# A change to a kernel

A Trainium2 kernel in raw Bass. Each change is traced through the code before it is run; then its result is given, and at the end why.

## The inputs

From the reference program:

~~~python
D_MODEL = 1024
BATCH = 1
SEQ = 1024
DEPTH = 2
N_META = 16
CHUNK = 64
NORM_EPS = 1e-6
GLA_HEADS = 4
GLA_DK = D_MODEL // (2 * GLA_HEADS)
GLA_DV = D_MODEL // GLA_HEADS
GLA_GATE_RANK = 16
GLA_GATE_NORMALIZER = 16.0
GLA_QK = GLA_HEADS * GLA_DK
GLA_V = GLA_HEADS * GLA_DV
GLA_IN = 2 * GLA_QK + 2 * GLA_V + GLA_GATE_RANK
GDN_HEADS = 8
GDN_DK = D_MODEL // GDN_HEADS
GDN_DV = 2 * GDN_DK
GDN_QK = GDN_HEADS * GDN_DK
GDN_V = GDN_HEADS * GDN_DV
GDN_IN = 2 * GDN_QK + 2 * GDN_V + 2 * GDN_HEADS
CONV_WIDTH = 4
N_GLA = (DEPTH + 1) // 2
N_GDN = DEPTH // 2
kernel_name = 'hybrid_gla_gdn_meta'
_drawn_inputs = setup_inputs
def setup_inputs(seed: int = 0) -> dict:
    key = jax.random.key(seed)
    ks = jax.random.split(key, 20)
    f32 = jnp.float32
    def nrm(k, shape, scale):
        return jax.random.normal(k, shape, f32) * scale
    x = nrm(ks[0], (BATCH, SEQ, D_MODEL), 1.0)
    meta_tokens = nrm(ks[1], (N_META, D_MODEL), 1.0)
    gla_norm = 1.0 + nrm(ks[2], (N_GLA, D_MODEL), 0.02)
    gla_w_in = nrm(ks[3], (N_GLA, D_MODEL, GLA_IN), D_MODEL ** -0.5)
    gla_w_gk = nrm(ks[4], (N_GLA, GLA_GATE_RANK, GLA_QK), GLA_GATE_RANK ** -0.5)
    gla_b_gk = nrm(ks[5], (N_GLA, GLA_QK), 0.02)
    gla_head_norm = 1.0 + nrm(ks[6], (N_GLA, GLA_DV), 0.02)
    gla_w_out = nrm(ks[7], (N_GLA, GLA_V, D_MODEL), GLA_V ** -0.5)
    gdn_norm = 1.0 + nrm(ks[8], (N_GDN, D_MODEL), 0.02)
    gdn_w_in = nrm(ks[9], (N_GDN, D_MODEL, GDN_IN), D_MODEL ** -0.5)
    gdn_conv_w = nrm(ks[10], (N_GDN, CONV_WIDTH, 2 * GDN_QK + GDN_V), CONV_WIDTH ** -0.5)
    a_init = jax.random.uniform(ks[11], (N_GDN, GDN_HEADS), f32, 1.0, 16.0)
    gdn_a_log = jnp.log(a_init)
    dt = jnp.exp(jax.random.uniform(ks[12], (N_GDN, GDN_HEADS), f32, math.log(1e-3), math.log(1e-1)))
    gdn_dt_bias = dt + jnp.log(-jnp.expm1(-dt))
    gdn_head_norm = 1.0 + nrm(ks[13], (N_GDN, GDN_DV), 0.02)
    gdn_w_out = nrm(ks[14], (N_GDN, GDN_V, D_MODEL), GDN_V ** -0.5)
    final_norm = 1.0 + nrm(ks[15], (D_MODEL,), 0.02)
    return {'x': x, 'meta_tokens': meta_tokens,
            'gla_norm': gla_norm, 'gla_w_in': gla_w_in, 'gla_w_gk': gla_w_gk, 'gla_b_gk': gla_b_gk,
            'gla_head_norm': gla_head_norm, 'gla_w_out': gla_w_out,
            'gdn_norm': gdn_norm, 'gdn_w_in': gdn_w_in, 'gdn_conv_w': gdn_conv_w, 'gdn_a_log': gdn_a_log,
            'gdn_dt_bias': gdn_dt_bias, 'gdn_head_norm': gdn_head_norm, 'gdn_w_out': gdn_w_out,
            'final_norm': final_norm}
def setup_inputs(seed=0):
    import zlib
    import numpy as np
    out = dict(_drawn_inputs(seed))
    spreads = {}
    factors = {'gla_b_gk': 8.0,
     'gla_head_norm': 4.598,
     'gdn_norm': 4.056,
     'gdn_head_norm': 5.749,
     'final_norm': 2.866}
    for name, (base, spread) in spreads.items():
        noise = np.random.default_rng([zlib.crc32(name.encode()), seed]).standard_normal(out[name].shape)
        drawn = base * np.exp(spread * noise) if base else spread * noise
        out[name] = jnp.asarray(drawn.astype(out[name].dtype))
    for name, factor in factors.items():
        out[name] = (out[name] * factor).astype(out[name].dtype)
    return out
~~~

## The kernel

This version passes the check below. Parts that the changes do not touch are left out, as marked.

~~~python
from contextlib import ExitStack
import math
import numpy as np
import concourse.bass as bass
from concourse import mybir
from concourse.alu_op_type import AluOpType as ALU
F32 = mybir.dt.float32
F32R = mybir.dt.float32r
I32 = mybir.dt.int32
ACT = mybir.ActivationFunctionType
AX = mybir.AxisListType
P = 128
D = 1024
KT = D // P
SEQ = 1024
NMETA = 16
# ... lines 17 to 23 left out
GH, GDK, GDV = 4, 128, 256
GRANK = 16
GQK, GV = GH * GDK, GH * GDV
NH, NDK, NDV = 8, 128, 256
NQK, NV = NH * NDK, NH * NDV
HP = NH // 2
# ... lines 30 to 54 left out
def wait(eng, sem, value):
    if isinstance(value, int) and value <= 0:
        return
    eng.wait_ge(sem, value)
# ... lines 59 to 69 left out
def gla_in(nc, S, T, x, meta, norm_w, w_in, w_gk, b_gk, head_norm):
    wv = w_in.rearrange("(k p) n -> p k n", p=P)
    ZW = 512
    NG = 2 * GV // ZW
    NX, NST, NR = 4, 6, KT
# ... lines 75 to 78 left out
    with ExitStack() as ctx:
        def sb(name, shape, dt=F32):
            return ctx.enter_context(nc.sbuf_tensor("ai_" + name, shape, dt))
        st = sb("st", [P, NST, ZW])
# ... lines 83 to 88 left out
        before, behind = (sb(n, [P, GH, NC2]) for n in ("fq", "fk"))
# ... lines 90 to 94 left out
        ss = [sb(f"ss{j}", [P, 1]) for j in range(NX)]
        rs = [sb(f"rs{j}", [P, 1]) for j in range(NX)]
        X = [Eb[:, :, :].rearrange("p h n -> p (h n)")[:, j * D:(j + 1) * D] for j in range(NX)]
        emb = Enb[:, :, :].rearrange("p h n -> p (h n)")
        hn = [emb[:, j * D:(j + 1) * D] for j in range(2)]
        junk, nw = emb[:, 2 * D:3 * D], emb[:, 3 * D:4 * D]
# ... lines 101 to 109 left out
        bank = [ctx.enter_context(nc.psum_tensor(f"ai_p{b}", [P, ZW], F32)) for b in range(8)]
# ... lines 111 to 650 left out
def split_w_out(nc, S, T, tag, w_out, whi, wlo, stage):
# ... lines 652 to 658 left out
    def hi(act, ks):
        for k in ks:
            act.wait_ge(S(f"{tag}_w_in{k % NS}"), 16 * (k // NS + 1))
            act.activation(whi[:, k, :], stage[k % NS], ACT.Copy).then_inc(S(f"{tag}_whi"), 1)
# ... lines 663 to 669 left out
def gla_scan(nc, S, T, w_out, x, meta, next_norm):
    with ExitStack() as ctx:
        def sb(name, shape, dt=F32):
            return ctx.enter_context(nc.sbuf_tensor(name, shape, dt))
        def ps(name, shape):
            return ctx.enter_context(nc.psum_tensor(name, shape, F32))
# ... lines 676 to 683 left out
        St = sb("as_s", [P, GH, GDV])
        decs = sb("as_dec", [P, GH, 1])
        at = sb("as_at", [P, GH, P])
        og = sb("as_og", [P, GH, GDV])
        oT_hi = sb("as_othi", [P, KT, P], F32R)
        oT_lo = sb("as_otlo", [P, KT, P], F32R)
        hn = sb("as_hn", [P, D])
        junk = sb("as_junk", [P, GDV])
        nw = sb("as_nw", [P, D])
        sums = sb("as_ss", [P, 2 * GH + 2])
        ss, rs = sums[:, 0:GH], sums[:, GH:2 * GH]
# ... lines 695 to 700 left out
        bank = [pT, pA]
# ... lines 702 to 706 left out
        def _(sp):
# ... lines 708 to 742 left out
            sp.dma_start(nw[:, :], bc(next_norm, [P, D])).then_inc(S("as_nw_in"), 16)
# ... lines 744 to 752 left out
        def _(pe):
# ... lines 754 to 776 left out
            def scan(s, has2):
# ... lines 778 to 787 left out
                for h in range(GH):
                    mm = pe.matmul(pO[:, h, :], qk[s.j][:, h, 2, :], St[:, h, :], start=(h % 2 == 0), stop=False,
                              skip_group_check=True)
                mm.then_inc(S("as_inter"), 1)
                wait(pe, S("as_at"), s.t + 1)
                for h in range(GH):
                    mm = pe.matmul(pO[:, h, :], at[:, h, :], v[s.j][:, h, :], start=False, stop=True,
                                   skip_group_check=True)
# ... lines 796 to 845 left out
        def _(dve):
            dve.memset(at[:, :, :], 0.0).then_inc(S("as_init"), 1)
# ... lines 848 to 909 left out
        def _(act):
# ... lines 911 to 918 left out
            def squares2(s):
# ... lines 920 to 922 left out
                act.activation(hn[:, :], hres[s.j][:, :], ACT.Square, accum_out=ss2[:, :]).then_inc(S("as_ss2"), 1)
# ... lines 924 to 944 left out
        def _(pool):
            pool.memset(St[:, :, :], 0.0).then_inc(S("as_zero"), 1)
# ... lines 947 to 969 left out
NCH = SEQ // C
# ... lines 971 to 986 left out
def blocks(flat, stride, size, s):
    x = 2 * s * (stride + 1)
    v = flat[:, 0:size // (2 * s) * x].rearrange("p (m x) -> p m x", x=x)
    def at(first):
        return v[:, :, first:first + s * stride].rearrange("p m (a c) -> p m a c", c=stride)[:, :, :, 0:s]
    return at(0), at(s), at(s * stride + s), at(s * stride)
def invert(dve, sem, flat, stride, size, ct, tt, tmp):
    step = 0
    s = 2
    while 2 * s <= size:
        A, X, Cb, _ = blocks(flat, stride, size, s)
# ... lines 998 to 1068 left out
class Arena:
    def __init__(self, nc, base):
        self.nc, self.base, self.made = nc, base, 0
    def at(self, offset, shape, dt=F32):
        self.made += 1
        return self.nc.alloc_sbuf_tensor_at(f"gdn{self.made}", shape, dt, offset=self.base + 4 * offset)
    def row(self, offset):
        def take(shape, dt=F32):
            at = row.end
            row.end = at + -(-math.prod(shape[1:]) // 8) * 8
            return self.at(at, shape, dt)
        row = Tensors()
        row.end, row.take = offset, take
        return row
FRONT, LATE, ARENA = 4192, 21360, 33976
def gdn_in(S, T, A, bank, w_in, a_log, dt_bias, conv_w):
# ... lines 1085 to 1088 left out
    ZW = 512
    NZ = NV // ZW
    TT = SEQ // P
    G3 = NZ - 1
    F = Tensors()
    if True:
# ... lines 1095 to 1102 stand in the diff
        xs = late.take([P, CONV - 1 + L])
        cv = late.take([P, L])
        tok = [late.take([P, NT, P]) for j in range(2)]
        assert late.end <= ARENA
        z_last = [[A.at(x_at + (2 * n + e) * ZW, [P, ZW], dt_)[:, :] for n in range(KT // 2)]
# ... lines 1108 to 1122 left out
        junk = sb([P, 4, P])
# ... lines 1124 to 1139 left out
        m_rows = m_sc[:, 0:NMETA * NMETA].rearrange("p (j i) -> p j i", i=NMETA)
# ... lines 1141 to 1147 left out
        def z_stored(eng, k):
            if k < G3 * TT:
                eng.wait_ge(S(f"ni_z_out{k % 4}"), 16 * (k // 4 + 1))
            else:
                eng.wait_ge(S(f"ni_zl_out{k % 2}"), 16 * ((k - G3 * TT) // 2 + 1))
# ... lines 1153 to 1169 left out
        def sync(sp, ahead):
            def load(n):
                wait(sp, S("ni_whi"), n - 1)
                wait(sp, S("ni_wlo"), n - 1)
                sp.dma_start(st[n % 2][:, :, :], wv[:, :, col(n):col(n) + P]).then_inc(S(f"ni_w_in{n % 2}"), 16)
            def load_z(p_):
# ... lines 1176 to 1179 left out
                elif p_ < NZ * KT - 4:
                    sp.wait_ge(S("ni_zhi"), p_ - 3)
                    sp.wait_ge(S("ni_zlo"), p_ - 3)
# ... lines 1183 to 1185 left out
            def load_gate():
                sp.wait_ge(S("ni_st1_zero"), 1)
                sp.dma_start(st[1][:, :, 0:NH], wv[:, :, c_gate:c_gate + NH]).then_inc(S("ni_gw_in"), 16)
# ... lines 1189 to 1254 left out
            def load_scores():
# ... lines 1256 to 1260 left out
                sp.dma_start(m_rows, T.gdn_scm).then_inc(S("ni_scm_in"), 16)
                sp.wait_ge(S("ni_qss_out"), 16)
                sp.dma_start(ln[:, 1, :], T.gdn_qss).then_inc(S("ni_qss_in"), 16)
            def store_decays():
# ... lines 1265 to 1271 left out
                sp.dma_start(T.decb[:, :, :], bc(T.gdn_dec.rearrange("(o h c) -> o h c", o=1, c=NCH), [P, NH, NCH]))\
                  .then_inc(S("ni_dec_in"), 16)
                for p in range(2):
                    for hp in range(HP):
                        h = 2 * hp + value_half(hp, p)
                        sp.dma_start(T.kd2m[p * C:p * C + NMETA, hp:hp + 1],
                                     T.gdn_kdm[h].rearrange("(j o) -> j o", o=1)).then_inc(S("ni_dec_in"), 16)
# ... lines 1279 to 1287 left out
            for p_ in range(6, NZ * KT - 4):
                load_z(p_)
                if p_ % KT == 3 and KT < p_ < G3 * KT:
                    for t in range(TT):
                        store_z(sp, (p_ // KT - 1) * TT + t)
# ... lines 1293 to 1297 left out
                        load_z(q)
                if p_ == KT + 5:
                    for j in range(2):
# ... lines 1301 to 1311 stand in the diff
            sp.dma_start(T.gdn_z[t * P:(t + 1) * P, :].rearrange("t (p x) -> t p x", p=2)[:, :, grp * NDV:(grp + 1) * NDV],
                         zs[z_slot(k)].rearrange("t (p x) -> t p x", p=2))\
              .then_inc(S(f"ni_z_out{k % 4}" if k < G3 * TT else f"ni_zl_out{k % 2}"), 16)
        def tensor(pe):
            def token_tiles(bank, src, b):
                for c in range(4):
                    s = NMETA + (4 * b + c) * P
                    mm = pe.transpose(bank[:, c, :], src[:, s:s + P], T.eye)
# ... lines 1320 to 1457 left out
        def z_ready(pe, p_):
            pe.wait_ge(S("ni_zhi"), p_ + 1)
            pe.wait_ge(S("ni_zlo"), p_ + 1)
        def z_product(pe, p_, t, e):
# ... lines 1462 to 1465 left out
            if kt == KT - 1 and e == 2:
                mm.then_inc(S("ni_zdone"), 1)
# ... lines 1468 to 1484 left out
        def z_used(eng, p_):
            if p_ % KT == KT - 1:
                eng.wait_ge(S("ni_zdone"), (p_ // KT + 1) * TT)
            else:
                eng.wait_ge(S("ni_zmm"), p_ // KT * (KT - 1) + p_ % KT + 1)
        def scalar(act):
            def split_hi(n):
# ... lines 1492 to 1496 left out
                act.activation(hi[n % 2][:, :, :], st[n % 2][:, :, :], ACT.Copy).then_inc(S("ni_whi"), 1)
            def z_hi(p_):
                if p_ >= NZ * KT - 4:
                    act.wait_ge(S(f"ni_zl_in{p_ % 4}"), 16)
                else:
                    act.wait_ge(S(f"ni_z_in{p_ % 4}"), 16 * (p_ // 4 + 1))
                if p_ < 4:
                    act.wait_ge(S("ni_mm"), NIN - 1 + p_ // 2)
                elif p_ < NZ * KT - 4:
                    z_used(act, p_ - 4)
                act.activation(z_half(hi, p_), z_half(st, p_), ACT.Copy).then_inc(S("ni_zhi"), 1)
# ... lines 1508 to 1526 left out
            def scores_out(h, b):
                act.wait_ge(S("ni_sct"), 3 * h + b + 1)
                if b < 2:
                    wait(act, S(f"ni_sc_out{b}"), 32 * h)
                    act.activation(stg[b], (trA, trB)[b][:, :, :], ACT.Copy).then_inc(S("ni_sce"), 1)
                else:
                    act.activation(stgm[:, h, :], trA[0:NMETA, 0, 0:NMETA], ACT.Copy).then_inc(S("ni_sce"), 1)
# ... lines 1534 to 1569 left out
            def window(n):
# ... lines 1571 to 1592 left out
                if n == v_tile(0):
                    act.wait_ge(S("ni_sst"), 1)
                    act.activation(sst[:, :], trA[0:NH * TT, 0, :], ACT.Copy).then_inc(S("ni_sse"), 1)
# ... lines 1596 to 1602 left out
            z_hi(2)
            silu(NIN - 1)
            for p_ in range(G3 * KT):
                z_hi(p_ + 3)
                if p_ % KT == KT - 1 and p_ // KT < G3 - 1:
# ... lines 1608 to 1621 stand in the diff
                act.wait_ge(S("ni_vtr"), 3 * (NV // P))
            elif k < G3 * TT:
                z_stored(act, k - 4)
            elif k < G3 * TT + 2:
                z_stored(act, G3 * TT - 4 + z_slot(k))
            else:
                z_stored(act, k - 2)
            act.activation(zs[z_slot(k)], z_bank(k), ACT.Silu).then_inc(S("ni_zev"), 1)
        def gpsimd(pool):
            def split_lo(n):
                pool.wait_ge(S("ni_whi"), n + 1)
                pool.tensor_tensor(lo[n % 2][:, :, :], st[n % 2][:, :, :], hi[n % 2][:, :, :].bitcast(F32),
                                   ALU.subtract).then_inc(S("ni_wlo"), 1)
            def z_lo(p_):
                pool.wait_ge(S("ni_zhi"), p_ + 1)
                pool.tensor_tensor(z_half(lo, p_), z_half(st, p_), z_half(hi, p_).bitcast(F32),
                                   ALU.subtract).then_inc(S("ni_zlo"), 1)
            pool.memset(st[1][:, :, :], 0.0).then_inc(S("ni_st1_zero"), 1)
# ... lines 1640 to 1647 left out
        def vector(dve):
# ... lines 1649 to 1672 left out
            def gate_logs():
# ... lines 1674 to 1683 left out
                dve.tensor_tensor(ax, mx, ax, ALU.subtract).then_inc(S("ni_abs"), 1)
# ... lines 1685 to 1695 left out
            def distances():
# ... lines 1697 to 1707 left out
                dve.tensor_tensor(m_drows, bc(m_g[:, 0, :].rearrange("p (j o) -> p j o", o=1), form),
                                  bc(m_g[:, 0:1, :], form), ALU.subtract).then_inc(S("ni_dd"), 1)
# ... lines 1710 to 1718 left out
            def exponents():
# ... lines 1720 to 1727 left out
                for w, src in enumerate((0, 1, 0)):
                    dve.tensor_tensor(ex[:, w, :], gs[:, 0, :], ln[:, src, :], ALU.subtract).then_inc(S("ni_expo"), 1)
                dve.wait_ge(S("ni_last"), 2)
                dve.tensor_tensor(kd[:, 1, :], kd[:, 0, :], ln[:, 0, :], ALU.subtract).then_inc(S("ni_expo"), 1)
                dve.tensor_tensor(kd[:, 0, :], kd[:, 0, :], ln[:, 0, :], ALU.subtract).then_inc(S("ni_expo"), 1)
                dve.tensor_tensor(m_kd[:, :], m_kd[:, :], m_ln[:, :], ALU.subtract).then_inc(S("ni_expo"), 1)
# ... lines 1734 to 1748 left out
            def systems():
# ... lines 1750 to 1779 left out
                dve.tensor_tensor(m_rows, m_rows, m_drows, ALU.mult).then_inc(S("ni_msys"), 1)
# ... lines 1781 to 1846 left out
        F.sync, F.tensor, F.scalar, F.gpsimd, F.vector = sync, tensor, scalar, gpsimd, vector
        F.store_z, F.z_stored, F.z_out, F.z_last_group, F.tiles = store_z, z_stored, z_out, z_last_group, G3 * TT
# ... lines 1849 to 1855 left out
def gdn_scan(S, T, A, bank, F, w_out, head_norm, out_norm, out):
    KO = NV // P
    R = [slice(0, C), slice(C, P)]
    RM = [slice(0, NMETA), slice(C, C + NMETA)]
    TT = SEQ // P
    B = Tensors()
    if True:
        ahead, behind = A.row(0), A.row(0)
        kq = [ahead.take([P, NH, 2, C]) for n in range(2)]
        ek = ahead.take([P, NH, 2, C])
        v = ahead.take([P, HP, NDV])
        um = ahead.take([P, HP, NMETA])
        hnw = ahead.take([P, KO])
        ss = ahead.take([P, HP])
# ... lines 1870 to 1903 stand in the diff
        def on_pool(kk):
            return kk % 2 == 0 and kk > 0
        def lo_made(eng, kk):
            if on_pool(kk):
# ... lines 1908 to 1914 stand in the diff
        pT = [p56[:, b, :].rearrange("p (x c) -> p x c", c=C) for b in range(2)]
        def tokens(eng, dst, src, row, n, rows, sem):
            for p in range(2):
                eng.dma_start(dst[rows[p], :, :].rearrange("t h d -> t (h d)"),
                              src[row:row + n, p * (NV // 2):(p + 1) * (NV // 2)]).then_inc(sem, 16)
        def sync_ahead(sp):
            for m in range(2):
                sp.dma_start(kq[m][:, :, :, :], T.gdn_kq[m]).then_inc(S(f"ns_in_kq{m}"), 16)
# ... lines 1923 to 1926 left out
        def sync(sp):
            def load_kq(m):
                wait(sp, S("ns_x"), m - 1)
                sp.dma_start(kq[m % 2][:, :, :, :], T.gdn_kq[m]).then_inc(S(f"ns_in_kq{m % 2}"), 16)
            def load_ek(m):
                wait(sp, S("ns_kqd"), m)
                sp.dma_start(ek[:, :, :, :].rearrange("q h w x -> q (h w x)"),
                             bc(T.gdn_ek[m:m + 1].rearrange("c h x -> c (h x)"), [P, NH * 2 * C])).then_inc(S("ns_in_ek"), 16)
            def load_ua(m):
                wait(sp, S("ns_o"), m - 1)
                if m == 1:
                    sp.wait_ge(S("ns_mds"), 2)
                for p in range(2):
                    src = T.gdn_ua.rearrange("(h p c) j x -> p c j h x", p=2, c=NCH)[:, m]
                    sp.dma_start(ua[m % 2][R[p], 0:2, :, :].rearrange("j h w x -> j h (w x)"), src[p, :, 0:2])\
                      .then_inc(S(f"ns_in_ua{m % 2}"), 16)
                    sp.dma_start(ua[m % 2][R[p], 2:4, 0, :], src[p, :, 2:4, 0:C]).then_inc(S(f"ns_in_ua{m % 2}"), 16)
                    sp.dma_start(ua[m % 2][R[p], 2:4, 1, :], src[1 - p, :, 2:4, C:2 * C])\
                      .then_inc(S(f"ns_in_ua{m % 2}"), 16)
            def keys(dst, row, n, rows, sem):
# ... lines 1947 to 1952 left out
            def load_v(m):
                wait(sp, S("ns_v"), m)
                tokens(sp, v, T.gdn_v, NMETA + m * C, C, R, S("ns_in_v"))
# ... lines 1956 to 1963 left out
            def load_meta():
                for p in range(2):
                    sp.dma_start(um[RM[p], :, :], T.gdn_uam.rearrange("(h p) j i -> p j h i", p=2)[p])\
                      .then_inc(S("ns_in_m"), 16)
# ... lines 1968 to 1980 stand in the diff
                    if 1 <= m < NCH - 2:
# ... lines 1982 to 2005 stand in the diff
                if m % 2 and m >= 5:
# ... lines 2007 to 2019 stand in the diff
                tokens(sp, og[m], T.gdn_z, m * C, C, R[::-1], S(f"ns_in_z{m}"))
            for m in range(NCH):
                chunk(m)
# ... lines 2023 to 2027 left out
        def tensor(pe):
# ... lines 2029 to 2036 left out
            def out_project(t):
# ... lines 2038 to 2040 left out
                if t == 0:
                    pe.wait_ge(S("ni_zev"), F.tiles + TT)
                for kk in range(KO):
                    whi, wlo = w_row(kk)
                    if t == 0:
                        pe.wait_ge(S("ns_whi"), kk + 1)
                        lo_made(pe, kk)
                    for e, (o, w_) in enumerate(((oT_hi, whi), (oT_hi, wlo), (oT_lo, whi))):
                        i = 3 * kk + e
                        for half in range(2):
                            mm = pe.matmul(pY[half], o[:, kk, :], w_[:, half * 512:half * 512 + 512],
                                           start=(i == 0), stop=(i == n - 1))
                            if i == n - 1:
# ... lines 2054 to 2060 stand in the diff
                        for d in range(2):
                            i0 = (a * 2 + d) * 2
                            mm = pe.transpose(pT[b][:, i0:i0 + 2, :], og[m % 2][:, 2 * b + a, d * P:(d + 1) * P], T.eye)
                    mm.then_inc(S("ns_oT"), 1)
            def meta(fill):
# ... lines 2066 to 2072 stand in the diff
                pe.wait_ge(S("ns_mkd"), 2)
                pe.wait_ge(S("ns_mvn"), 2)
                for rnd in range(2):
                    if rnd:
                        pe.wait_ge(S("ns_su"), 4)
                    for a in range(2):
                        for p in range(2):
                            hp = 2 * rnd + a
                            mm = pe.matmul(pS[p][:, a, :], ktm[RM[p], hp, :], vn[RM[p], hp, :], start=True, stop=True)
                    mm.then_inc(S("ns_mds"), 1)
                    fill(8)
            def plan(m):
                if m < 2:
                    return ((14, 8, 0, 12, 28), (8, 10, 0, 14, 24))[m]
                if m < 4:
                    return ((0, 6, 6, 6, 12), (10, 12, 6, 14, 24))[m - 2]
                return ((0, 8, 4, 8, 28), (8, 8, 4, 8, 20))[m % 2]
            def chunk(m, fill):
                j = m % 2
# ... lines 2092 to 2117 stand in the diff
                if m == NCH - 1:
                    fill(after_s + rest)
                    outputs(m - 1)
# ... lines 2121 to 2124 left out
                for rnd in range(2):
                    if rnd:
                        pe.wait_ge(S("ns_su"), 8 * m + 12)
                    for a in range(2):
                        for p in range(2):
                            hp = 2 * rnd + a
# ... lines 2131 to 2150 left out
        def scalar(act):
            def load_z(m):
                wait(act, S("ns_oT"), 2 * (m - 1))
                if m % 2 == 0:
                    F.z_stored(act, F.tiles + m // 2)
                tokens(act, og[m % 2], T.gdn_z, m * C, C, R[::-1], S(f"ns_in_z{m % 2}"))
            def high(m):
                half = m % 2
                for b in range(2):
                    act.wait_ge(S("ns_oT"), 2 * m + b + 1)
                    act.activation(oT_hi[:, 8 * b:8 * b + 8, half * C:half * C + C], pT[b], ACT.Copy)\
                       .then_inc(S("ns_othi"), 1)
                if m + 2 < NCH:
                    load_z(m + 2)
# ... lines 2165 to 2186 stand in the diff
                t, j = m // 2, m % 2
                others(m, 0)
                if j == 0 and m >= 2:
                    high(m - 1)
                act.wait_ge(S("ns_v"), m + 1)
                if m:
# ... lines 2193 to 2217 stand in the diff
            high(NCH - 1)
            norm2(TT - 2)
            norm2(TT - 1)
        def vector(dve):
            def lo(m):
                half = m % 2
                for b in range(2):
                    dve.wait_ge(S("ns_othi"), 2 * m + b + 1)
                    dve.tensor_tensor(oT_lo[:, 8 * b:8 * b + 8, half * C:half * C + C], pT[b],
                                      oT_hi[:, 8 * b:8 * b + 8, half * C:half * C + C].bitcast(F32), ALU.subtract)\
# ... lines 2228 to 2238 left out
            def split_low(kk):
                dve.wait_ge(S("ns_whi"), kk + 1)
                k = w_index(kk)
# ... lines 2242 to 2248 stand in the diff
            def chunk(m):
# ... lines 2250 to 2258 stand in the diff
                    final((m - 5) // 2)
                dve.wait_ge(S("ns_v"), m + 1)
                if m:
# ... lines 2262 to 2268 stand in the diff
                    for a in range(2):
                        for p in range(2):
                            hd = 2 * (2 * rnd + a) + value_half(2 * rnd + a, p)
                            dve.scalar_tensor_tensor(St[:, hd, :], St[:, hd, :], T.decb[:, hd, m:m + 1], pS[p][:, a, :],
                                                     ALU.mult, ALU.add).then_inc(S("ns_su"), 1)
                dve.wait_ge(S("ns_rs"), 2 * m + 2)
# ... lines 2275 to 2293 stand in the diff
                    for p in range(2):
                        hd = 2 * (2 * rnd + a) + value_half(2 * rnd + a, p)
                        dve.tensor_copy(St[:, hd, :], pS[p][:, a, :]).then_inc(S("ns_su"), 1)
            dve.wait_ge(S("ns_in_hnw"), 16)
            for m in range(NCH):
                chunk(m)
            lo(NCH - 1)
# ... lines 2301 to 2304 left out
        def gpsimd(pool):
            def decayed(m):
                pool.wait_ge(S(f"ns_in_kq{m % 2}"), 16 * (m // 2 + 1))
                pool.wait_ge(S("ns_in_ek"), 16 * m + 16)
                pool.tensor_tensor(kq[m % 2][:, :, :, :], kq[m % 2][:, :, :, :], ek[:, :, :, :], ALU.mult)\
                    .then_inc(S("ns_kqd"), 1)
            def weighed(m):
                pool.wait_ge(S(f"ns_in_kt{m % 2}"), 32 * (m // 2 + 1))
                pool.tensor_tensor(kt[m % 2][:, :, :], kt[m % 2][:, :, :], bc(T.kd2[:, :, m:m + 1], [P, HP, NDK]),
# ... lines 2314 to 2319 left out
            def norm2(t):
                pool.wait_ge(S("ns_ss2"), t + 1)
                rsqrt(ss2, D, t, "ns_rs2")
# ... lines 2323 to 2329 stand in the diff
                if m + 2 < NCH:
                    weighed(m + 1)
                for kk in SPLITS.get(m, ()):
                    split_low(kk)
            def split_low(kk):
# ... lines 2335 to 2349 stand in the diff
            norm2(TT - 2)
            norm2(TT - 1)
        B.ahead, B.sync, B.tensor, B.scalar, B.gpsimd, B.vector = sync_ahead, sync, tensor, scalar, gpsimd, vector
    return B
def gdn(nc, S, T, w_in, a_log, dt_bias, conv_w, w_out, head_norm, out_norm, out):
    base = -(-nc.sbuf_base // 32) * 32
    with nc.sbuf_tensor("gdn", [P, ARENA + 8], F32), nc.psum_tensor("gdn_banks", [P, 8, 512], F32) as bank, \
            nc.Block() as block:
        A = Arena(nc, base)
        F = gdn_in(S, T, A, bank, w_in, a_log, dt_bias, conv_w)
# ... lines 2360 to 2380 left out
def build(nc, a, out):
    T = Tensors()
    with ExitStack() as ctx:
        S = Sems(nc)
        def sb(name, shape, dt=F32, where=ctx):
            return where.enter_context(nc.sbuf_tensor(name, shape, dt))
        def dram(name, shape):
            return nc.dram_tensor(name, shape, F32).ap()
        T.k_dram, T.starts_dram = a["k"], a["starts"]
        T.gla_qk = dram("gla_qk", [GH, 3, P, TP])
        T.gla_kx = dram("gla_kx", [GH, P, NT, C])
        T.gla_ko = dram("gla_ko", [TP, GQK])
        T.gla_v = dram("gla_v", [TP, GV])
        T.gla_z = dram("gla_z", [TP, GV])
        T.h1 = dram("h1", [TP, D])
        T.gdn_kq = dram("gdn_kq", [NCH, P, NH, 2, C])
        T.gdn_k = dram("gdn_k", [L, NQK])
        T.gdn_v = dram("gdn_v", [L, NV])
        T.gdn_z = dram("gdn_z", [SEQ, NV])
        T.gdn_gb = dram("gdn_gb", [2, NH * NCH, C])
        T.gdn_gbm = dram("gdn_gbm", [NH, 2, NMETA])
        T.gdn_sc = dram("gdn_sc", [P, C, 2 * C])
        T.gdn_scm = dram("gdn_scm", [NH, NMETA, NMETA])
        T.gdn_qss = dram("gdn_qss", [NH * SEQ // C, C])
        T.gdn_ua = dram("gdn_ua", [P, C, 2 * C])
        T.gdn_uam = dram("gdn_uam", [NH, NMETA, NMETA])
        T.gdn_ek = dram("gdn_ek", [NCH, NH, 2 * C])
        T.gdn_dec = dram("gdn_dec", [P])
        T.gdn_kdm = dram("gdn_kdm", [NH, NMETA])
        T.k = sb("consts", [P, K_END])
        T.eye = T.k[:, K_EYE:K_EYE + P]
        T.causal = T.k[:, K_CAUSAL:K_CAUSAL + P].rearrange("p (o c) -> p o c", o=1)
        T.minus_half = sb("minus_half", [P, 1])
# ... lines 2414 to 2421 left out
        T.pe_carrier = lambda: nc.tensor.ldweights(zero_w[:, :], tile_position=(0, 0))
        T.dve_carrier = lambda: nc.vector.tensor_copy(spare[0][:, 0:1], spare[0][:, 1:2])
        T.pool_carrier = lambda: nc.gpsimd.tensor_tensor(spare[1][:, 0:1], spare[1][:, 1:2], spare[1][:, 1:2], ALU.add)
        T.cw = sb("conv_taps", [P, CONV, (2 * NQK + NV) // P])
        T.kd2 = sb("gdn_kd2", [P, HP, NCH])
        T.kd2m = sb("gdn_kd2m", [P, HP])
        T.decb = sb("gdn_decb", [P, NH, NCH])
# ... lines 2429 to 2464 left out
~~~

## The check

Each version is built for the chip and then run in the instruction-level simulator with its race detector on. The run must end, and the outputs must be finite and agree with the reference within bounds. A version can fail by a data race, a semaphore race, a deadlock, NaN or inf, wrong values, a read of memory that it has not written, or a refusal by the build. The simulator fills memory that was never written with NaN and refuses most reads of bytes that still belong to an earlier tile.

## Change 1, to the kernel above

~~~diff
--- before.py
+++ after.py
@@ -1095,8 +1095,8 @@
         early, late = A.row(FRONT), A.row(LATE)
         def sb(shape, dt=F32):
             return early.take(shape, dt)
+        st = [late.take([P, KT, P]) for j in range(2)]
         vT = [late.take([P, L]) for j in range(2)]
-        st = [late.take([P, KT, P]) for j in range(2)]
         hi = [late.take([P, KT, P], F32R) for j in range(2)]
         lo = [late.take([P, KT, P], F32R) for j in range(2)]
         x_at = late.end
@@ -1301,11 +1301,10 @@
                         sp.wait_ge(S(f"ni_kq_out{j}"), 16 * NH)
                     sp.wait_ge(S("ni_ek_out"), 16 * NH)
                     ahead(sp)
+            sp.wait_ge(S("ni_dec_in"), 16 + 16 * NH)
             sp.wait_ge(S("ni_u"), 4)
+            sp.dma_start(T.gdn_uam, m_rows).then_inc(S("ni_uam_out"), 16)
             sp.dma_start(T.gdn_ua, sc[:, 0:2 * C * C].rearrange("p (j x) -> p j x", x=2 * C)).then_inc(S("ni_ua_out"), 16)
-            sp.dma_start(T.gdn_uam, m_rows).then_inc(S("ni_ua_out"), 16)
-            sp.wait_ge(S("ni_ua_out"), 32)
-            sp.wait_ge(S("ni_dec_in"), 16 + 16 * NH)
         def store_z(sp, k):
             sp.wait_ge(S("ni_zev"), k + 1)
             grp, t = k // TT, k % TT
@@ -1608,14 +1607,11 @@
                     for t in range(TT):
                         z_out(act, p_ // KT * TT + t)
             k = (G3 - 1) * TT
-            z_out(act, k)
-            z_out(act, k + 1)
-            for n in range(5):
-                z_hi(G3 * KT + 3 + n)
-                z_out(act, k + 2 + n)
-            z_out(act, k + 7)
-            z_out(act, k + 8)
-            z_out(act, k + 9)
+            for n in range(TT + 2):
+                if 2 <= n < 7:
+                    z_hi(G3 * KT + 1 + n)
+                z_out(act, k + n)
+                store_z(act, k + n)
         def z_out(act, k):
             act.wait_ge(S("ni_zdone"), k + 1)
             if k < 4:
@@ -1870,34 +1866,33 @@
         ss2 = ahead.take([P, 1])
         assert ahead.end <= FRONT
         behind.end = ahead.end
+        St = behind.take([P, NH, NDV])
+        oT_hi = behind.take([P, KO, P], F32R)
+        oT_lo = behind.take([P, KO, P], F32R)
+        og = [behind.take([P, HP, NDV]) for n in range(2)]
+        vn = behind.take([P, HP, NDV])
         kt = [behind.take([P, HP, NDK]) for n in range(2)]
         ua = [behind.take([P, HP, 2, C]) for n in range(2)]
         h = [behind.take([P, D]) for n in range(2)]
-        St = behind.take([P, NH, NDV])
-        vn = behind.take([P, HP, NDV])
-        oT_hi = behind.take([P, KO, P], F32R)
-        oT_lo = behind.take([P, KO, P], F32R)
-        og = [behind.take([P, HP, NDV]) for n in range(2)]
-        first_row = behind.end
-        junk_early = A.at(first_row + 2 * D, [P, 2 * HP, P])
-        assert first_row + 3 * D <= LATE
         junk = T.hn_hi_f32[:, :, D:TP]
         nw = T.hn_lo_f32[:, :, D:TP]
-        places = [first_row + 2 * D * n for n in range(KO - KT)]
+        EARLY = 2
+        first_row = behind.end
+        places = [first_row + 2 * D * n for n in (0, 1, 4, 5, 6, 7, 2, 3)]
         rows_hi = [A.at(at, [P, D], F32R) for at in places]
         rows_lo = [A.at(at + D, [P, D], F32R) for at in places]
         rows_raw = [A.at(at + D, [P, D]) for at in places]
         vm = h[1][:, :].rearrange("p (h x) -> p h x", x=NDV)
         ktm = ua[1][:, :, :, :].rearrange("p h w c -> p h (w c)")
         def w_row(kk):
-            if 1 <= kk <= KT:
-                return T.hn_hi[:, kk - 1, 0:D], T.hn_lo[:, kk - 1, 0:D]
-            n = kk - KT if kk else 0
+            if EARLY <= kk < EARLY + KT:
+                return T.hn_hi[:, kk - EARLY, 0:D], T.hn_lo[:, kk - EARLY, 0:D]
+            n = kk if kk < EARLY else kk - KT
             return rows_hi[n][:, :], rows_lo[n][:, :]
         def w_raw(kk):
-            if 1 <= kk <= KT:
-                return T.hn_lo_f32[:, kk - 1, 0:D]
-            return rows_raw[kk - KT if kk else 0][:, :]
+            if EARLY <= kk < EARLY + KT:
+                return T.hn_lo_f32[:, kk - EARLY, 0:D]
+            return rows_raw[kk if kk < EARLY else kk - KT][:, :]
         assert first_row + 2 * D * (KO - KT) <= ARENA
         def w_index(kk):
             return (2 * (kk // 4) + 1 - kk % 2) * 2 + kk // 2 % 2
@@ -1908,7 +1903,7 @@
                 eng.wait_ge(S("ns_wlo_p"), kk // 2)
             else:
                 eng.wait_ge(S("ns_wlo"), 1 if kk == 0 else (kk + 1) // 2 + 1)
-        pX = [bank[:, 2 * p:2 * p + 2, :].rearrange("p a (b v) -> p (a b) v", v=NDV) for p in range(2)]
+        pK, pQ = (bank[:, 2 * p:2 * p + 2, :].rearrange("p a (b v) -> p (a b) v", v=NDV) for p in range(2))
         p56 = bank[:, 4:6, :]
         pY = [bank[:, 6 + n, :] for n in range(2)]
         pS = [p56[:, p, :].rearrange("p (h v) -> p h v", v=NDV) for p in range(2)]
@@ -1968,13 +1963,11 @@
                 tokens(sp, vm, T.gdn_v, 0, NMETA, RM, S("ns_in_m"))
                 keys(ktm, 0, NMETA, RM, S("ns_in_m"))
             def load_w(kk):
-                if kk >= KT:
-                    sp.wait_ge(S("ns_whi"), kk - KT + 1)
-                    lo_made(sp, kk - KT)
-                if kk > KT:
-                    sp.wait_ge(S("ns_ss"), 16)
                 sp.dma_start(w_raw(kk), w_out[w_index(kk) * P:(w_index(kk) + 1) * P, :])\
-                  .then_inc(S(f"ns_w_in{kk % KT}"), 16)
+                  .then_inc(S(f"ns_w_in{kk // 2}"), 16)
+            def load_rows(*rows):
+                for kk in rows:
+                    load_w(kk)
             def chunk(m):
                 if m + 1 < NCH:
                     load_ua(m + 1)
@@ -1982,24 +1975,22 @@
                         load_kt(m + 1)
                 if m + 2 < NCH:
                     load_kq(m + 2)
-                if m + 1 < NCH:
-                    if m + 1 > 0:
-                        load_ek(m + 1)
-                    load_v(m + 1)
-                if m == 0:
-                    for t in range(2, 4):
-                        F.store_z(sp, F.tiles + t)
-                if m == 1:
-                    for t in range(4, TT):
-                        F.store_z(sp, F.tiles + t)
-                    sp.wait_ge(S("ni_zdone"), F.tiles + TT)
-                    for kk in range(1, KT):
-                        load_w(kk)
+                    load_ek(m + 2)
                 if m == 2:
+                    load_rows(6, 7, 8)
+                if m == 3:
                     for k in range(F.tiles + TT - 2, F.tiles + TT):
                         F.z_stored(sp, k)
-                    for kk in range(KT, KO):
-                        load_w(kk)
+                    load_rows(12, 13)
+                if m + 1 < NCH:
+                    load_v(m + 1)
+                if m == 1:
+                    sp.wait_ge(S("ni_zdone"), F.tiles + TT)
+                    load_rows(2, 3, 4, 5)
+                if m == 2:
+                    load_rows(9, 10, 11)
+                if m == 3:
+                    load_rows(14, 15)
                     load_h(0)
                     load_h(1)
                     sp.dma_start(nw, bc(out_norm.rearrange("o (a b) -> o a b", b=P), [P, KT, P])).then_inc(S("ns_in_nw"), 16)
@@ -2007,13 +1998,16 @@
                     store_out((m - 5) // 2)
                 if m % 2 == 0 and m >= 6:
                     next_h((m - 6) // 2)
+            sp.wait_ge(S("ni_uam_out"), 16)
             load_meta()
-            load_ua(0)
             load_kt(0)
             load_kt(1)
-            load_w(0)
-            for k in range(F.tiles - TT, F.tiles + 2):
-                F.store_z(sp, k)
+            load_ek(1)
+            sp.wait_ge(S("ni_ua_out"), 16)
+            load_ua(0)
+            for n in range(2):
+                sp.wait_ge(S(("ni_zhi", "ni_zlo")[n]), KT * F.tiles // TT + 4)
+            load_rows(0, 1)
             for k in range(F.tiles - 4, F.tiles + 1):
                 F.z_stored(sp, k)
             for m in range(2):
@@ -2054,7 +2048,7 @@
                                 mm.then_inc(S("ns_y"), 1)
                             yield
             def outputs(m):
-                pe.wait_ge(S("ns_og"), 8 * m + 8)
+                pe.wait_ge(S("ns_og"), HP * (m + 1))
                 wait(pe, S("ns_otlo"), 2 * m)
                 for b in range(2):
                     for a in range(2):
@@ -2066,7 +2060,7 @@
                 pe.wait_ge(S("ni_zev"), F.tiles + 2)
                 pe.wait_ge(S("ns_in_m"), 96)
                 for hp, p, q in pairs():
-                    mm = pe.matmul(pX[q][RM[q], hp, :], um[RM[p], hp, :], vm[RM[p], hp, :], start=(hp % 2 == 0),
+                    mm = pe.matmul(pK[RM[q], hp, :], um[RM[p], hp, :], vm[RM[p], hp, :], start=(hp % 2 == 0),
                                    stop=True, skip_group_check=True)
                 mm.then_inc(S("ns_mv"), 1)
                 fill(10)
@@ -2092,26 +2086,28 @@
                 after_x, after_v, after_o, after_s, rest = plan(m)
                 pe.wait_ge(S("ns_kqd"), m + 1)
                 pe.wait_ge(S("ns_su"), 8 * m + 8)
-                wait(pe, S("ns_og"), 8 * m)
+                wait(pe, S("ns_og"), HP * m)
                 for hp, p, q in pairs():
                     hd = 2 * hp + p
-                    mm = pe.matmul(pX[p][:, hp, :], kq[m % 2][:, hd, :, :].rearrange("p w c -> p (w c)"), St[:, hd, :],
-                                   start=(hp % 2 == 0), stop=False, skip_group_check=True)
+                    pe.matmul(pK[R[p], hp, :], kq[m % 2][:, hd, p, :], St[:, hd, :], start=(hp % 2 == 0), stop=True,
+                              skip_group_check=True)
+                    mm = pe.matmul(pQ[R[1 - p], hp, :], kq[m % 2][:, hd, 1 - p, :], St[:, hd, :], start=(hp % 2 == 0),
+                                   stop=False, skip_group_check=True)
                 mm.then_inc(S("ns_x"), 1)
                 if j == 0 and m >= 2:
                     outputs(m - 1)
                 fill(after_x)
                 pe.wait_ge(S(f"ns_in_ua{m % 2}"), 96 * (m // 2 + 1))
-                pe.wait_ge(S("ns_r"), 2 * m + 2)
+                pe.wait_ge(S("ns_r"), m + 1)
                 for hp, p, q in quarters():
-                    mm = pe.matmul(pX[q][R[q], hp, :], ua[m % 2][R[p], hp, 0, :], v[R[p], hp, :],
+                    mm = pe.matmul(pK[R[q], hp, :], ua[m % 2][R[p], hp, 0, :], v[R[p], hp, :],
                                    start=(hp % 2 == 0), stop=True, skip_group_check=True)
                 mm.then_inc(S("ns_v"), 1)
                 fill(after_v)
                 pe.wait_ge(S("ns_vn0"), m + 1)
                 pe.wait_ge(S("ns_vn1"), m + 1)
                 for hp, p, q in quarters():
-                    mm = pe.matmul(pX[p][R[1 - p], hp, :], ua[m % 2][R[q], hp, 1, :], vn[R[q], hp, :], start=False,
+                    mm = pe.matmul(pQ[R[1 - p], hp, :], ua[m % 2][R[q], hp, 1, :], vn[R[q], hp, :], start=False,
                                    stop=True, skip_group_check=True)
                 mm.then_inc(S("ns_o"), 1)
                 fill(after_o)
@@ -2165,22 +2161,24 @@
             def norm2(t):
                 act.wait_ge(S("ns_yd"), 2 * t + 2)
                 wait(act, S("ns_final"), t)
-                wait(act, S("ns_ss"), 8 * min(2 * t + 4, NCH))
+                wait(act, S("ns_ss"), HP * min(2 * t + 4, NCH))
                 act.activation(junk, h[t % 2].rearrange("p (a b) -> p a b", b=P), ACT.Square,
                                accum_out=ss2[:, :]).then_inc(S("ns_ss2"), 1)
             def split(kk):
-                act.wait_ge(S(f"ns_w_in{kk % KT}"), 16 * (kk // KT + 1))
+                act.wait_ge(S(f"ns_w_in{kk // 2}"), 32)
                 k = w_index(kk)
                 raw = w_raw(kk)
                 act.activation(w_row(kk)[0], raw, ACT.Copy, scale=hnw[:, k:k + 1]).then_inc(S("ns_whi"), 1)
                 if on_pool(kk):
                     act.wait_ge(S("ns_whi"), kk + 1)
                     act.activation(raw, raw, ACT.Copy, scale=hnw[:, k:k + 1]).then_inc(S("ns_wsc"), 1)
-            SPLITS = {(0, 0): (0,), (2, 0): (1, 2, 3), (2, 1): (4, 5, 6, 7), (3, 0): (8, 9, 10, 11), (3, 1): (12, 13, 14, 15)}
-            Z_OUT = {(0, 1): (2, 3), (1, 0): (4, 5), (2, 0): (6, 7)}
+            SPLITS = {(0, 1): (0, 1), (2, 1): (2, 3), (2, 2): (4, 5), (3, 0): (6, 7), (3, 1): (8, 9),
+                      (3, 2): (10, 11, 12, 13, 14, 15)}
+            Z_OUT = {(0, 0): (2, 3), (1, 0): (4, 5), (2, 0): (6, 7)}
             def others(m, place):
                 for t in Z_OUT.get((m, place), ()):
                     F.z_out(act, F.tiles + t)
+                    F.store_z(act, F.tiles + t)
                 for kk in SPLITS.get((m, place), ()):
                     split(kk)
             def chunk(m):
@@ -2193,25 +2191,23 @@
                     act.wait_ge(S("ns_ds"), 2 * m)
                 else:
                     act.wait_ge(S("ns_mds"), 2)
-                act.activation(vn[R[0], :, :], pX[0][R[0], :, :], ACT.Copy).then_inc(S("ns_vn0"), 1)
+                act.activation(vn[:, 0:2, :], pK[:, 0:2, :], ACT.Copy).then_inc(S("ns_vn0"), 1)
                 others(m, 1)
                 if j == 0 and m >= 4:
                     norm2(t - 2)
                 act.wait_ge(S("ns_o"), m + 1)
-                wait(act, S("ns_ss"), 8 * m)
+                wait(act, S("ns_ss"), HP * m)
                 wait(act, S("ns_ss2"), t - 1)
-                wait(act, S("ns_og"), 8 * m)
-                scrap = junk_early if m < 2 else junk
+                wait(act, S("ns_og"), HP * m)
                 for hp in range(HP):
-                    for p in range(2):
-                        r = R[1 - p]
-                        act.activation(scrap[r, 2 * hp:2 * hp + 2, :], pX[p][r, hp, :].rearrange("p (a b) -> p a b", b=P),
-                                       ACT.Square, accum_out=ss[r, hp:hp + 1]).then_inc(S("ns_ss"), 1)
+                    act.activation(pK[:, hp, :], pQ[:, hp, :], ACT.Square, accum_out=ss[:, hp:hp + 1])\
+                       .then_inc(S("ns_ss"), 1)
+                others(m, 2)
                 if j:
                     high(m - 1)
-            act.wait_ge(S("ni_ua_out"), 32)
+            act.wait_ge(S("ni_ua_out"), 16)
             act.wait_ge(S("ns_mv"), 1)
-            act.activation(vn[RM[0], :, :], pX[0][RM[0], :, :], ACT.Copy).then_inc(S("ns_mvn"), 1)
+            act.activation(vn[RM[0], :, :], pK[RM[0], :, :], ACT.Copy).then_inc(S("ns_mvn"), 1)
             act.wait_ge(S("ns_in_hnw"), 16)
             for m in range(NCH):
                 chunk(m)
@@ -2242,7 +2238,7 @@
                 w_hi, w_lo = w_row(kk)
                 dve.scalar_tensor_tensor(w_lo, w_raw(kk), hnw[:, k:k + 1], w_hi.bitcast(F32),
                                          ALU.mult, ALU.subtract).then_inc(S("ns_wlo"), 1)
-            SPLITS = {(0, 1): (0,), (2, 0): (1,), (2, 1): (3, 5, 7), (3, 0): (9, 11), (3, 1): (13, 15)}
+            SPLITS = {(0, 1): (0,), (1, 1): (1,), (2, 1): (3, 5), (3, 0): (7,), (3, 1): (9, 11, 13, 15)}
             def others(m, place):
                 for kk in SPLITS.get((m, place), ()):
                     split_low(kk)
@@ -2250,9 +2246,7 @@
                 t, j = m // 2, m % 2
                 dve.wait_ge(S("ns_in_v"), 32 * m + 32)
                 dve.wait_ge(S("ns_x"), m + 1)
-                for p in range(2):
-                    dve.tensor_tensor(v[R[p], :, :], v[R[p], :, :], pX[p][R[p], :, :], ALU.subtract)\
-                       .then_inc(S("ns_r"), 1)
+                dve.tensor_tensor(v[:, :, :], v[:, :, :], pK[:, :, :], ALU.subtract).then_inc(S("ns_r"), 1)
                 if j == 0 and m >= 2:
                     lo(m - 1)
                 if j and m >= 5:
@@ -2262,7 +2256,7 @@
                     dve.wait_ge(S("ns_ds"), 2 * m)
                 else:
                     dve.wait_ge(S("ns_mds"), 2)
-                dve.tensor_copy(vn[R[1], :, :], pX[1][R[1], :, :]).then_inc(S("ns_vn1"), 1)
+                dve.tensor_copy(vn[:, 2:4, :], pK[:, 2:4, :]).then_inc(S("ns_vn1"), 1)
                 others(m, 0)
                 for rnd in range(2 if m < NCH - 1 else 0):
                     dve.wait_ge(S("ns_ds"), 2 * m + rnd + 1)
@@ -2275,19 +2269,17 @@
                 dve.wait_ge(S(f"ns_in_z{m % 2}"), 32 * (m // 2 + 1))
                 og_ = og[m % 2]
                 for hp in range(HP):
-                    for p in range(2):
-                        r = R[1 - p]
-                        dve.scalar_tensor_tensor(og_[r, hp, :], pX[p][r, hp, :], ss[r, hp:hp + 1], og_[r, hp, :],
-                                                 ALU.mult, ALU.mult).then_inc(S("ns_og"), 1)
+                    dve.scalar_tensor_tensor(og_[:, hp, :], pQ[:, hp, :], ss[:, hp:hp + 1], og_[:, hp, :],
+                                             ALU.mult, ALU.mult).then_inc(S("ns_og"), 1)
                 others(m, 1)
                 if m >= 2 and j:
                     residual(t - 1, 0)
                     residual(t - 1, 1)
                 if j:
                     lo(m - 1)
-            dve.wait_ge(S("ni_ua_out"), 32)
+            dve.wait_ge(S("ni_ua_out"), 16)
             dve.wait_ge(S("ns_mv"), 1)
-            dve.tensor_copy(vn[RM[1], :, :], pX[1][RM[1], :, :]).then_inc(S("ns_mvn"), 1)
+            dve.tensor_copy(vn[RM[1], :, :], pK[RM[1], :, :]).then_inc(S("ns_mvn"), 1)
             for rnd in range(2):
                 dve.wait_ge(S("ns_mds"), rnd + 1)
                 for a in range(2):
@@ -2323,7 +2315,7 @@
             def chunk(m):
                 if m + 1 < NCH:
                     decayed(m + 1)
-                pool.wait_ge(S("ns_ss"), 8 * m + 8)
+                pool.wait_ge(S("ns_ss"), HP * (m + 1))
                 rsqrt(ss, NDV, m, "ns_rs")
                 if m % 2 == 0 and m >= 4:
                     norm2(m // 2 - 2)
@@ -2335,15 +2327,16 @@
                 pool.wait_ge(S("ns_wsc"), kk // 2)
                 w_hi, w_lo = w_row(kk)
                 pool.tensor_tensor(w_lo, w_raw(kk), w_hi.bitcast(F32), ALU.subtract).then_inc(S("ns_wlo_p"), 1)
-            SPLITS = {2: (2, 4, 6, 8), 3: (10, 12, 14)}
+            SPLITS = {2: (2, 4), 3: (6, 8, 10, 12, 14)}
             pool.wait_ge(S("ni_zlo"), KT * F.tiles // TT + KT)
+            decayed(0)
+            pool.wait_ge(S("ns_kqd"), 1)
             pool.wait_ge(S("ns_in_m"), 96)
             for p in range(2):
                 kd_ = T.kd2m[RM[p], :].rearrange("p (h o) -> p h o", o=1)
                 pool.tensor_tensor(ktm[RM[p], :, :], ktm[RM[p], :, :], bc(kd_, [NMETA, HP, NDK]), ALU.mult)\
                     .then_inc(S("ns_mkd"), 1)
             pool.wait_ge(S("ns_mkd"), 2)
-            decayed(0)
             weighed(0)
             for m in range(NCH):
                 chunk(m)
~~~

### Trace

1. The diff, in order.
 - `gdn_in` rows: `st` moves before `vT` in the LATE row.
 - `sync` tail: the `ni_dec_in` wait comes first. `T.gdn_uam` is stored on the new `ni_uam_out`, and `ni_ua_out` now ends at 16.
 - `scalar`: z tiles 16..25 are stored by the Scalar queue.
 - `gdn_scan` layout: `St`, `oT_*`, `og`, `vn` come before `kt`, `ua`, `h`. `junk_early` goes. Rows 0 and 1 are early, 2..9 sit in `hn`, 10..15 in `places`.
 - PSUM: `pX[p]` becomes `pK` (banks 0-1) and `pQ` (banks 2-3).
 - `load_w`: semaphore `kk // 2`, and its waits are dropped. Row, `ek`, meta and `ua` loads are reordered.
 - Counts: `ns_r` becomes 1 per chunk; `ns_og` and `ns_ss` become `HP` per chunk.
 - Squares go into `pK`. `SPLITS` and `Z_OUT` are rescheduled. `decayed(0)` moves up.

2. Arena sums, in words.
 - Ahead: kq 2048, ek 1024, v 1024, um 64, hnw 16, ss 8, ss2 8 give 4192, equal to `FRONT`.
 - Behind: St to 6240, oT_hi 8288, oT_lo 10336, og 12384, vn 13408, kt 14432, ua 15456, h 17504. So `first_row` = 17504, and eight rows of 2048 end at 33888, under 33976.
 - Late: st 21360..23408, vT to 25488 (L = 1040), hi to 27536, lo to 29584, `x_at` = 29584. The total is unchanged by the swap.

3. Does row 1 destroy live data? It covers 19552..21600, so its raw half reaches 240 words into `st[0]`. The preamble waits `ni_zhi` and `ni_zlo` at `KT * F.tiles // TT + 4` = 8·24/8+4 = 28, so pieces 0..27 have been read out of `st`. Pieces 28..31 use `ni_zl_in` and no `st` reuse wait; `z_last` at `x_at` looks like their home, though `z_half` is left out. With the old order row 1 would have hit `vT`, which explains the swap.

4. Rows 10..15: n = kk-8 gives places 4,5,6,7,2,3.
 - Rows 10, 11 cover 25696..29792 (hi, lo, the start of `z_last`). They load after `ni_zdone` 32 was waited in chunk 1.
 - Rows 12, 13 cover 29792..33888, likewise after it.
 - Rows 14, 15 cover 21600..25696, over st, vT and the start of hi. `z_out` waits `ni_vtr` for its first tiles, which suggests that `zs` lies on `vT`. These rows load after `F.z_stored` of tiles 30 and 31.
 - Rows 2..9 reuse `hn` after the same `ni_zdone` wait. The removed `ns_ss` wait guarded `junk_early`, which is gone.

5. What may `load_meta`, `load_kt` and `load_ek(1)` overwrite while the `ua` store still reads `sc`? They write um (below FRONT), ktm 14944..15456, vm 16480..17504, kt 13408..14432 and ek. The source is 2·C·C = 8192 words; St, oT and og occupy exactly 4192..12384, 8192 words. The placement of `sc` is left out, so this is consistent rather than proved. `vn` and `St` are written after `ni_ua_out` 16, and `og` loads after it too. The DRAM reads match: `load_meta` follows `ni_uam_out`, `load_ua(0)` follows `ni_ua_out`.

6. z stores on another queue: can increments of one semaphore mix? SP stores k = 0..15 (at p_ = 11 and 19). Scalar stores 16..31. Before tile 16, `z_out` waits `z_stored(12)`, so each `ni_z_out` increment is ordered after the previous one. Tiles 24 and 25 start the two `ni_zl_out`; 26 waits 24, and so on by `z_stored(act, k - 2)`. `store_z` waits `ni_zev` for the activation. All 32 tiles are stored once.

7. `Z_OUT` (0, 0) now puts tiles 26, 27 before `vn0` of chunk 0. Deadlock? It needs `ni_zdone` 28, while PE stops at `ns_vn0`. A tile takes 8·3 = 24 products, so two tiles need 48. PE's fills before that wait are 10 + 8 + 8 in `meta`, 14 after x, 8 after v: 48 exactly. The totals 26 + 62 + 56 = 144 equal six tiles, so the unit fits. Tiles 24 and 25 are already covered, since `meta` waits `ni_zev` at tiles + 2. Chunk 1 place 0 needs 96 of 106 available; chunk 2 has all 144. The fill generator is left out, but the count closes with no slack.

8. Other waits.
 - SP `load_ek(1)` waits `ns_kqd` 1. Pool makes it by `decayed(0)`, now ahead of the meta work; the split loop ends at piece 25+6 = 31, so `ni_zlo` reaches 32 without later SP work.
 - SP chunk m waits `ns_kqd` m+2 for `load_ek(m + 2)`. Pool's `decayed(m + 1)` needs kq and ek issued in SP chunk m-1 or the preamble. Trip 0: ek(1) is preamble work. Trip 14: ek(16) is not loaded, because `m + 2 < NCH` fails.
 - Scalar (2,1) needs rows 2, 3 from SP chunk 1; (3,0) needs 6, 7, issued in SP chunk 2 before `load_v(3)`. Rows 12..15 come in SP chunk 3 behind `ns_kqd` 5, made at the start of Pool chunk 3, after Pool split rows 2 and 4; those need Scalar (2,2) only. No cycle.
 - Pair semaphores: both rows of a pair increment `ns_w_in{kk // 2}` and `split` waits 32. `ns_whi` stays in row order 0..15; Vector takes 0,1,3,5,7,9..15 odd and Pool the even rows from 2, matching `lo_made`.

9. PSUM layout. Old `pX[p]` rows R[p] held keys and R[1-p] queries; weights `kq[..., p, :]` and `kq[..., 1 - p, :]` give the same 64 rows each. `pK[R[q]]` receives the ua product and `pQ[R[1 - p]]` accumulates. The Trainium skill states that a `first_mm` clears one bank on the written quadrants. hp 0 and 2 start each bank half and hp 1, 3 overwrite, provided `pairs()` (left out) runs hp upward per half. O uses `start=False` onto columns set by the x group in `pQ`; the v starts touch only `pK`. Sums survive.

10. Bank sharing. In the scan, Scalar copies `pK[:, 0:2]` (bank 0) and Vector `pK[:, 2:4]` (bank 1): disjoint. At meta both read banks 0-1, Scalar in partitions 0..15 and Vector in 64..79: quadrants 0 and 2. The skill's PSUM page measures different quadrants of one bank as clean. The v matmuls from row tiles 0 and 64 may meet in one bank in different partition halves; the page's measured error concerns the same quadrant, while AWS's text is stricter on row tiles. A residual risk remains.

11. Squares write `pK` after `ns_o` m+1, and PE waited for both vn copies before O, so `pK` is dead. The operand is fp32 from Scalar, legal in PSUM. Next x waits `ns_og` HP·m; those products follow `ns_rs`, which follows all `ns_ss`. `ss` reuse waits `ns_og` HP·m. For m = 0 it is vacuous; for m = 15 it is 60, with norm2 capped at HP·16 = 64. `v -= pK` gives one `ns_r`, awaited at m+1.

12. Weighing: no failing line is found. The riskiest access is row 1 over `st[0]`, closed by the `ni_zhi`/`ni_zlo` 28 waits. Next are the exact 48 fills and the unseen place of `sc`. A race would be the likeliest failure; the forecast is a pass.

Verdict before the run: it passes the check (chance of passing: 77 in 100).

### Result

The version deadlocked.

~~~text
DeadlockException: Deadlock detected!
simulate(): machine quiescent with 21 timeline(s) still parked — deadlock:
  core 0 I-11747: parked on SemWait { wait: SyncWait { sync_type: semaphore, id: 170, ant_name: Some("ns_v"), wait_mode: sem_ge_imm, wait_value: Some(4), wait_reg: None }, receive_overhead_ns: 4 }
  core 0 I-12222: parked on SemWait { wait: SyncWait { sync_type: semaphore, id: 227, ant_name: Some("ns_ss"), wait_mode: sem_ge_imm, wait_value: Some(16), wait_reg: None }, receive_overhead_ns: 35 }
  core 0 I-13367: parked on SemWait { wait: SyncWait { sync_type: semaphore, id: 170, ant_name: Some("ns_v"), wait_mode: sem_ge_imm, wait_value: Some(4), wait_reg: None }, receive_overhead_ns: 11 }
  core 0 I-4950: parked on SemWait { wait: SyncWait { sync_type: semaphore, id: 170, ant_name: Some("ns_v"), wait_mode: sem_ge_imm, wait_value: Some(4), wait_reg: None }, receive_overhead_ns: 0 }
[cut]
~~~

## Trying a fix

The waits for `ns_v` 4 fit Scalar, Vector and `load_v(4)`; `ns_ss` 16 is Pool's in chunk 3. The message is cut before any PE line. `plan` spends 30 products in chunk 2, then 10 after x in chunk 3. At six per row, product 36 opens row 6, so PE awaits `ns_wlo_p` 3 before v. The changed Pool `SPLITS` makes row 6 only after `ns_ss` 16, which needs v and O: a cycle. Two more follow: `after_v` reaches row 8, also Pool's; `after_o` reaches row 9, which Vector makes after `ns_ds`, not yet issued. `after_s` ends with row 11; its place is partly left out, likely between state rounds. Rows 6 and 8 belong in Pool chunk 2, rows 9 and 11 at Vector place 0; the fills stay unchanged.

~~~diff
--- before.py
+++ after.py
@@ -2239,5 +2239,5 @@
                 dve.scalar_tensor_tensor(w_lo, w_raw(kk), hnw[:, k:k + 1], w_hi.bitcast(F32),
                                          ALU.mult, ALU.subtract).then_inc(S("ns_wlo"), 1)
-            SPLITS = {(0, 1): (0,), (1, 1): (1,), (2, 1): (3, 5), (3, 0): (7,), (3, 1): (9, 11, 13, 15)}
+            SPLITS = {(0, 1): (0,), (1, 1): (1,), (2, 1): (3, 5), (3, 0): (7, 9, 11), (3, 1): (13, 15)}
             def others(m, place):
                 for kk in SPLITS.get((m, place), ()):
@@ -2328,5 +2328,5 @@
                 w_hi, w_lo = w_row(kk)
                 pool.tensor_tensor(w_lo, w_raw(kk), w_hi.bitcast(F32), ALU.subtract).then_inc(S("ns_wlo_p"), 1)
-            SPLITS = {2: (2, 4), 3: (6, 8, 10, 12, 14)}
+            SPLITS = {2: (2, 4, 6, 8), 3: (10, 12, 14)}
             pool.wait_ge(S("ni_zlo"), KT * F.tiles // TT + KT)
             decayed(0)
~~~

Pool now makes row 6 after Scalar (3, 0) and row 8 after Scalar (3, 1), without `ns_ss` 16. Vector makes row 9 before awaiting `ns_ds`; row 11 waits for Scalar (3, 2), which needs O but no state update. Low rows keep their order, so `lo_made` still counts correctly. `decayed(4)` comes later, but nothing before it needs it. A later race over reused rows, hidden by the deadlock, remains the main risk; a pass is likelier. Chance of passing: 80 in 100.

The patched version passed the check.

The pass, in the simulator and not on a chip, confirms the two lists together; neither was run alone. The body of `fill` is left out, but the parked waits place the Tensor engine in the fill after x of chunk 3: Vector, parked at `ns_v` 4, has already seen `ns_x` 4 and issued the subtraction that raises `ns_r` to 4, and SP, parked in `load_v(4)`, has already issued `load_ua(3)`. The patch cures the cycles and leaves the fills unchanged. It gives up the change's later Pool split of rows 6 and 8: `decayed(4)`, and with it `load_ek(5)` and the loads of rows 12 to 15, now follows row 8. Row 11's move rests on a guess at left-out lines; no run shows that it was needed.

## Why change 1 failed

The rule that decides the case comes from the code: work that an engine interleaves is still in that engine's program order. A row reached by a `fill` must be made without waiting on any increment that the same engine raises later.

Before the change the lists kept that rule: Pool made rows 6 and 8 in its chunk 2, and Vector made row 9 at place (3, 0). A chip would hang too, since the Trainium skill's page on hangs names unsatisfiable semaphore waits.

The trace in hindsight. Step 8 went wrong at "No cycle." It followed the splits of rows 2 and 4 and their makers, but left out the Tensor engine as consumer of row 6 through `lo_made(pe, kk)`. It noted that `lo_made` matches the division of rows, never when each wait is met.

Step 7 counted the z fills exactly through chunk 1, then stopped at "chunk 2 has all 144"; no step ran `plan(2)` and `plan(3)` into `out_project`. The printed `yield` gives 6 units a row, and 30 + 66 = 96 here agrees with 48 + 48 in the steady plan. Setting 30 + 10 beside Pool's new list for chunk 3, which follows `ns_ss` at `HP * (m + 1)`, would have shown row 6 demanded too early. The same count carried on through `after_v` and `after_o` would have shown rows 8 and 9.

Step 12's forecast of a pass and its choice of a race as the likeliest failure fall with this.

To carry over. When a change delays the making of operand rows, count the units that the consumer's interleaved fill takes before each of its own increments, and check that no row reached there is made behind a wait on that increment or on one that follows from it.
